# Two-layer modulated transformer with windowed attention, Fourier mixing, pooling mixer and MLPs

A Trainium2 kernel in Tile, and a series of changes to it. Each change is traced through the code, then its result is given.

The kernel runs two transformer layers over 512 tokens of width 1024 and keeps the residual on chip in `HT`, as eight slices of 128 channels. Layer 0 mixes with Fourier and windowed-attention branches, layer 1 with a banded pooling mixer, and each ends in an `mlp`. Most matrix products go through `mm3`, which takes both operands already split into high and low parts and accumulates three TensorE matmuls in a PSUM bank; VectorE, ScalarE and GpSimd do the normalisation, softmax and splitting. `Feed` streams weights through four raw buffers, converts them on demand in `get` or early in `beat`, and `tick` runs deferred jobs, among them those that build the modulation columns `mv`. Every tile comes from a tagged pool with a fixed slot count, and the tracked reads and writes of each tile order the engines.

## The inputs

The reference program's inputs, by name, type and shape:

~~~text
x: float32 [1, 512, 1024]
c: float32 [1, 1024]
ctx: float32 [1, 256, 1024]
c_ctx: float32 [1024]
w_mod: float32 [2, 1024, 6144]
b_mod: float32 [2, 6144]
norm1_g: float32 [2, 1024]
norm2_g: float32 [2, 1024]
w_in_even: float32 [1, 1024, 2048]
w_four: float32 [1, 4, 128, 128]
q_norm_g: float32 [1, 64]
k_norm_g: float32 [1, 64]
rpb: float32 [1, 8, 15, 31]
w_out_even: float32 [1, 1024, 1024]
w_pool: float32 [1, 4, 256, 256]
pool_scale: float32 [1, 1024]
w_mlp1: float32 [2, 1024, 4096]
w_mlp2: float32 [2, 4096, 1024]
~~~

## The kernel

This version passes the check below. Parts that the changes do not touch are left out, as marked.

~~~python
from contextlib import ExitStack
import numpy as np
import concourse.bass as bass
import concourse.tile as tile
from concourse import mybir
from concourse._compat import with_exitstack
F32 = mybir.dt.float32
F32R = mybir.dt.float32r
AF = mybir.ActivationFunctionType
ALU = mybir.AluOpType
AX = mybir.AxisListType
PSUM = bass.MemoryType.PSUM
DRAM = bass.MemoryType.DRAM
P = 128
D = 1024
KT = D // P
N = 512
L = 256
H = 8
HID = 4096
HALF = 256
EPS = 1e-6
NEG = -1.0e30
C_ID = 0
C_ONE = 128
C_MASK = 256
C_W = 400
BANDS = [(0, 0, 120), (112, 120, 232), (224, 232, 344), (336, 344, 456), (384, 456, 512)]
BAND_W = 288
@with_exitstack
def body(ctx: ExitStack, tc: tile.TileContext, x, c, cx, c_ctx, w_mod, b_mod, norm1_g, norm2_g,
# ... lines 32 to 34 left out
    cp = ctx.enter_context(tc.tile_pool(name="cp", bufs=1))
    tp = ctx.enter_context(tc.tile_pool(name="tp", bufs=4))
    pp = ctx.enter_context(tc.tile_pool(name="pp", bufs=1, space=PSUM))
    dp = ctx.enter_context(tc.tile_pool(name="dp", bufs=1, space=DRAM))
    PB = {"s": 3, "t": 2, "m": 3}
    uid = [0]
    def nm(s):
        uid[0] += 1
        return f"{s}_{uid[0]}"
    def small(s, w):
        return cp.tile([P, w], F32, tag=nm("c" + s), name=nm(s))
    def tmp(s, w, bufs=4):
        return tp.tile([P, w], F32, tag=f"{s}{w}", name=nm(s), bufs=bufs)
    def bank(tag, s):
        return pp.tile([P, 512], F32, tag=tag, name=nm(s), bufs=PB[tag])
    class Slots:
        def __init__(self, stack, name, sizes):
            self.p = stack.enter_context(tc.tile_pool(name=name, bufs=1))
            self.sizes = sizes
        def __call__(self, tag, s, dt=F32, shape=(P, 512)):
            return self.p.tile(list(shape), dt, tag=tag, name=nm(s), bufs=self.sizes[tag])
    pe = [0.0]
    jobs = []
    def later(fn, after=0.0):
        jobs.append((pe[0] + after, fn))
    def tick():
        for i, (t, fn) in enumerate(jobs):
            if t <= pe[0]:
                jobs.pop(i)
                fn()
                break
        W.beat()
    def flush():
        while jobs:
            jobs.pop(0)[1]()
    def split(src, hi, lo, eng=None):
        nc.scalar.copy(hi, src)
        (eng or nc.vector).tensor_tensor(lo, src, hi.bitcast(F32), op=ALU.subtract)
    def mm3(ps, lh, ll, rh, rl, start, stop):
        nc.tensor.matmul(ps, lh, rh, start=start, stop=False)
        nc.tensor.matmul(ps, lh, rl, start=False, stop=False)
        nc.tensor.matmul(ps, ll, rh, start=False, stop=stop)
        pe[0] += 3 * ps.shape[-1] / 2400.0
    hp = ctx.enter_context(tc.tile_pool(name="hp", bufs=1))
    HT = hp.tile([P, KT, N], F32, name="h")
    hT = [HT[:, k, :] for k in range(KT)]
    sil = small("sil", 16)
    mv = {}
    class Feed:
        def __init__(self, nr):
            self.nr = nr
            self.raws = Slots(ctx, "wr", {"wr": nr})
            self.items, self.loaded, self.out = [], 0, 0
            self.wait = {"w": [], "m": []}
            self.last, self.gap = 0.0, 2.5
            self.halves, self.ready = [], {}
            self.fin = None
        def pool(self, stack, name, nh):
            self.halves.append([Slots(stack, name, {"wh": nh, "wl": nh}), nh])
        def w(self, key, src, a, b):
            self.items.append(["w", key, src, (P, a, b), None, 0.0])
        def m(self, l, v):
            for k in range(KT):
                src = w_mod[l, P * k:P * (k + 1), D * v:D * (v + 1)].unsqueeze(1)
                yield ["m", (l, v, k), src, (P, 1, D), None, 0.0]
        def load(self, n=None):
            while self.loaded < len(self.items) and self.out < self.nr and (n is None or n > 0):
                it = self.items[self.loaded]
                it[4] = self.raws("wr", "wr", shape=it[3])
                nc.sync.dma_start(it[4], it[2])
                it[5] = pe[0]
                self.wait[it[0]].append(it)
                self.loaded += 1
                self.out += 1
                if n is not None:
                    n -= 1
        def one(self, kind, auto=True, eng=None):
            if not self.wait[kind]:
                return False
            _, key, _, shape, raw, _ = it = self.wait[kind][0]
            if kind == "w":
                room = [h for h in self.halves if h[1] > 0]
                if not room:
                    return False
                h = max(room, key=lambda e: e[1])
                h[1] -= 1
                hi, lo = h[0]("wh", "wh", F32R, shape), h[0]("wl", "wl", F32R, shape)
                split(raw, hi, lo, eng)
                self.ready[key] = (hi, lo, h)
            else:
                self.mac(key, raw)
            it[4] = None
            self.wait[kind].pop(0)
            self.out -= 1
            if auto:
                self.load()
            return True
        def beat(self):
            for kind in ("w", "m"):
                if self.wait[kind] and pe[0] - self.wait[kind][0][5] > 4.0:
                    if kind == "w":
                        self.one("w")
                    elif self.wait["m"][0][1][2] == 0 and self.fin:
                        pass
                    elif pe[0] - self.last > self.gap:
                        self.one("m")
                        self.last = pe[0]
        def get(self, key):
            while key not in self.ready:
                r = self.one("w") or self.one("m")
                assert r, key
            return self.ready[key][0:2]
        def done(self, key):
            self.ready.pop(key)[2][1] += 1
        def mac(self, key, w):
            l, v, k = key
            if k == 0:
                if self.fin:
                    self.finish()
                self.acc = tp.tile([P, D], F32, tag="macc", name=nm("macc"), bufs=1)
                nc.vector.tensor_scalar(self.acc, w[:, 0, :], sil[:, k:k + 1], None, op0=ALU.mult)
            else:
                nc.vector.scalar_tensor_tensor(self.acc, w[:, 0, :], sil[:, k:k + 1], self.acc, op0=ALU.mult, op1=ALU.add)
            if k == KT - 1:
                self.fin = (l, v)
                later(lambda: self.fin == (l, v) and self.finish(), 3.5)
        def finish(self):
            (l, v), self.fin = self.fin, None
            ps = bank("t", "pmv")
            for g in range(4):
                nc.tensor.matmul(ps[32 * g:32 * g + 32, 0:256], ones[:, 0:32], self.acc[:, 256 * g:256 * g + 256],
                                 start=True, stop=True, tile_position=(0, 32 * g))
            ms = tp.tile([P, 256], F32, tag="ms", name=nm("ms"), bufs=2)
            nc.vector.tensor_copy(ms, ps[:, 0:256])
            later(lambda: self.columns(l, v, ms), 1.5)
        def columns(self, l, v, ms):
            pt = bank("t", "pmvt")
            for b in range(2):
                nc.tensor.transpose(pt[:, 128 * b:128 * b + 128], ms[:, 128 * b:128 * b + 128], ident)
            r = small(f"mv{l}{v}", 8)
            nc.vector.tensor_tensor(r.rearrange("p (g b) -> p g b", g=4),
                                    pt[:, 0:256].rearrange("p (b g e) -> p g b e", b=2, g=4)[:, :, :, 0],
                                    bcol(l, v).rearrange("p (g b) -> p g b", g=4), op=ALU.add)
            if v == 4:
                nc.vector.scalar_tensor_tensor(r, r, 1.0, g2col[l], op0=ALU.add, op1=ALU.mult)
            if v == 1:
                nc.vector.scalar_tensor_tensor(r, r, 1.0, g1col[l], op0=ALU.add, op1=ALU.mult)
            if (l, v) == (1, 2):
                nc.vector.tensor_tensor(r, r, psc, op=ALU.mult)
            mv[l, v] = r
    W = Feed(4)
    W.pool(ctx, "wx", 5)
    O = Slots(ctx, "ox", {"o": 10})
    mix = ctx.enter_context(ExitStack())
    A = Slots(mix, "ax", {"a": 22})
    ph1 = mix.enter_context(ExitStack())
    B = Slots(ph1, "bx", {"b": 27, "ft": 1})
    wif = w_in[0].rearrange("(k p) n -> p k n", p=P)
    wof = w_out[0].rearrange("(k p) n -> p k n", p=P)
    def in_piece(name, col, q):
        W.w((name, q), wif[:, 2 * q:2 * q + 2, col:col + 512], 2, 512)
# ... lines 196 to 200 left out
    def some(src, n):
        for _ in range(n):
            if src:
                W.items.append(src.pop(0))
    for q in range(4):
        in_piece("kc", 1024, q)
# ... lines 207 to 224 left out
    kc = cp.tile([P, C_W], F32, name="kc")
    nc.sync.dma_start(kc, kconst)
    ident = kc[:, C_ID:C_ID + P]
    ones = kc[:, C_ONE:C_ONE + P]
    rb = B("b", "rb", shape=(96, P))
    xn = [[B("b", "xn") for _ in range(2)] for _ in range(4)]
# ... lines 231 to 235 left out
    def chunk_load(j):
        res = []
        for q in range(4):
            for v in range(2):
                t = A("a", "wm", shape=(P, 2, 256))
                nc.sync.dma_start(t, w_mod[0, 256 * q:256 * (q + 1), D * v + 256 * j:D * v + 256 * (j + 1)].rearrange(
                    "(k p) n -> p k n", p=P))
                res.append(t)
        return res
    ch = [chunk_load(0)]
    W.load(2)
    ch.append(chunk_load(1))
    W.load(2)
    eps = small("eps", 1)
    nc.vector.memset(eps, EPS)
    sst = B("b", "sst", shape=(P, KT, 32))
    nc.gpsimd.memset(sst, 0.0)
    pc = bank("t", "pcol")
    nc.tensor.transpose(pc[:, 0:32], ra, ident[0:32, 0:32])
# ... lines 255 to 258 left out
    nc.scalar.activation(se, ca[:, 0:16], AF.Exp, scale=-1.0)
    nc.vector.tensor_scalar(se, se, 1.0, None, op0=ALU.add)
    nc.vector.reciprocal(se, se)
    warm = small("warm", 1)
# ... lines 263 to 265 left out
    def rstd_cols(ss, n, w):
        r = tmp("rcol", n)
        nc.scalar.activation(r, ss, AF.Sqrt, bias=eps, scale=1.0 / w)
        nc.vector.reciprocal(r, r)
        return r
    def rows(r, n):
        ps = bank("t", "prow")
        for j in range(n):
            nc.tensor.transpose(ps[:, j * P:(j + 1) * P], r[:, j:j + 1].to_broadcast([P, P]), ident)
        return ps
    def nat_rstd(tiles):
        n = len(tiles)
        ss = tp.tile([P, 2, n], F32, tag=f"ssn{n}", name=nm("ssn"), bufs=1)
        for t in range(n):
            for hf in range(2):
                sq = B("b", "sq")
                nc.scalar.activation(sq, tiles[t][hf], AF.Square, accum_out=ss[:, hf, t:t + 1])
        nc.vector.tensor_tensor(ss[:, 0, :], ss[:, 0, :], ss[:, 1, :], op=ALU.add)
        return rstd_cols(ss[:, 0, :], n, D)
    for t in range(4):
# ... lines 286 to 295 left out
    def bcol(l, v):
        return cb[:, 48 * l + 8 * v:48 * l + 8 * v + 8]
# ... lines 298 to 300 left out
    def make_nt(n):
        for _ in range(n):
            nt.append(B("b", "nt"))
            nc.vector.tensor_tensor(nt[-1], hT[len(nt) - 1], rx, op=ALU.mult)
    make_nt(2)
    md = [cp.tile([P, 2, 2, 2], F32, name=f"md{j}") for j in range(4)]
    def mod_sum(j):
# ... lines 308 to 314 left out
        ms = tp.tile([P, 256], F32, tag="ms", name=nm("ms"), bufs=2)
# ... lines 316 to 329 left out
    def md_cols(k, e):
        t = md[k // 2]
        return t[:, k % 2, 1, e:e + 1], t[:, k % 2, 0, e:e + 1]
    def to_tiles(ap):
        return ap.rearrange("p (i r c) -> p i r c", i=4, r=8)
    def from_grid(ap):
        return ap.rearrange("p (r i c) -> p i r c", r=8, i=4)
    uh, ul = [None] * KT, [None] * KT
    def make_u(k):
        sc, sh = md_cols(k, 0)
        uh[k], ul[k], u = B("b", "uh", F32R), B("b", "ul", F32R), B("b", "u")
        nc.scalar.activation(to_tiles(uh[k]), from_grid(nt[k]), AF.Identity, bias=sh, scale=sc)
        nc.vector.tensor_scalar(to_tiles(u), from_grid(nt[k]), sc, sh, op0=ALU.mult, op1=ALU.add)
        nc.vector.tensor_tensor(ul[k], u, uh[k].bitcast(F32), op=ALU.subtract)
    def u_mm(ps, piece, k, t):
        hi, lo = piece
        ts = slice(t * P, (t + 1) * P)
        mm3(ps, uh[k][:, ts], ul[k][:, ts], hi[:, k % 2, :], lo[:, k % 2, :], k == 0, k == KT - 1)
# ... lines 348 to 350 left out
    def after_mod(j):
        make_u(2 * j)
        if j:
            W.one("w", False)
        make_u(2 * j + 1)
        W.one("w", False)
# ... lines 357 to 361 left out
    make_nt(6)
    def step(j, between=None):
        kp = W.get(("k", j))
        if j == 0:
            for a, b in ((uh, 0), (ul, 0), (uh, 1)):
                for t in range(4):
                    nc.tensor.matmul(kps[t], a[0][:, t * P:(t + 1) * P], kp[b][:, 0, :], start=(a is uh and b == 0),
                                     stop=False)
        else:
            for t in range(4):
                u_mm(kps[t], kp, 2 * j, t)
        if between:
            between(0)
        if j < 3:
            ms = mod_sum(j + 1)
            if j == 0:
                ch.append(chunk_load(3))
        for t in range(4):
            u_mm(kps[t], kp, 2 * j + 1, t)
            if t == 0 and j < 3:
                mod_cols(j + 1, ms)
            if between and t % 2:
                between(1 + t // 2)
        W.done(("k", j))
        vp = W.get(("v", j))
        for k in (2 * j, 2 * j + 1):
            for t in range(2):
                u_mm(vps[t], vp, k, t)
            if between:
                between(3 + k % 2)
        if j < 3:
            after_mod(j + 1)
# ... lines 394 to 417 left out
    def head_squares(pss):
        res = [A("a", "hsq") for _ in pss]
        for sq, ps in zip(res, pss):
            nc.scalar.activation(sq, ps, AF.Square)
        return res
    def head_sums(sqs):
        n = len(sqs)
        ss = tmp("hss", n * H, 2)
        for t, sq in enumerate(sqs):
            nc.vector.tensor_reduce(ss[:, t * H:(t + 1) * H], sq.rearrange("p (h d) -> p h d", h=H), axis=AX.X, op=ALU.add)
        return rstd_cols(ss, n * H, 64)
    def head_rstd(pss):
        return head_sums(head_squares(pss))
    def heads(ap):
        return ap.rearrange("p (h d) -> p h d", d=64)
    def normed(dst, ps, r, t):
        nc.vector.tensor_tensor(heads(dst), heads(ps), r[:, t * H:(t + 1) * H].unsqueeze(2).to_broadcast([P, H, 64]),
                                op=ALU.mult)
# ... lines 436 to 448 left out
    def k_columns(h):
        ps = bank("t", "pkt")
        for t in range(4):
            s = ks[t][h // 4][:, h % 4].rearrange("p a d -> p (a d)")
            nc.tensor.transpose(ps[:, t * P:(t + 1) * P], s.bitcast(F32), ident)
        kT[h] = A("a", "kT", F32R)
        if h % 2:
            nc.vector.tensor_copy(kT[h], ps)
        else:
            nc.scalar.copy(kT[h], ps)
# ... lines 459 to 490 left out
    def uc_b(k2):
        ucl[k2] = B("b", "ucl", F32R, (P, 2, L))
        nc.vector.tensor_tensor(ucl[k2], ucs[k2], uch[k2].bitcast(F32), op=ALU.subtract)
    kss = []
    def context(i):
        if i == 0:
            nc.vector.tensor_copy(rc[:, 0:L], rows(cr, 2)[:, 0:L])
        elif i < 4:
            uc_a(i - 1)
        if i == 3:
            uc_b(0)
            kss.extend(head_squares(kps))
# ... lines 503 to 506 left out
    V = [A("a", "V") for _ in range(4)]
# ... lines 508 to 526 left out
    dtab = dp.tile([8, 16, 15, 48], F32, name="dtab")
# ... lines 528 to 535 left out
    def c_mm(ps, piece, k, t):
        hi, lo = piece
        ts = slice(t * P, (t + 1) * P)
        mm3(ps, uch[k // 2][:, k % 2, ts], ucl[k // 2][:, k % 2, ts], hi[:, k % 2, :], lo[:, k % 2, :], k == 0, k == KT - 1)
    def ctx_proj(name):
        pss = [bank("m", "pj"), bank("m", "pj")]
        for k in range(KT):
            p = W.get((name, k // 2))
            for t in range(2):
                c_mm(pss[t], p, k, t)
            if k % 2:
                W.done((name, k // 2))
            tick()
        return pss
# ... lines 550 to 567 left out
    def channel_tables():
        for dst, e in ((ag, 0), (bg, 1)):
            ps = bank("s", "pab")
            nc.tensor.matmul(ps, ftab[5][:, e * P:(e + 1) * P], w4, start=True, stop=True)
            if e:
                nc.vector.tensor_copy(dst, ps)
            else:
                nc.scalar.copy(dst, ps)
    xoh, xol = [None] * 4, [None] * 4
    def fold(g, ps):
        f, fe, fo = B("b", "f"), B("b", "fe"), B("b", "fo")
        nc.scalar.copy(f.rearrange("p (r i c) -> p r i c", r=8, i=4), ps.rearrange("p (i r c) -> p r i c", i=4, r=8))
        nc.gpsimd.memset(fe[:, 257:384], 0.0)
        nc.gpsimd.memset(fo[:, 0:1], 0.0)
        nc.vector.tensor_tensor(fe[:, 1:256], f[:, 1:256], f[:, 511:256:-1], op=ALU.add)
        nc.vector.tensor_copy(fe[:, 0:257:256], f[:, 0:257:256])
        nc.vector.tensor_tensor(fo[:, 1:256], f[:, 1:256], f[:, 511:256:-1], op=ALU.subtract)
        later(lambda: channels(g, fe, fo), 3.5)
# ... lines 586 to 619 left out
    def bias_load(h, tb):
        for r in range(8):
            nc.sync.dma_start(tb[16 * r:16 * r + 16, 0:384].rearrange("p (k x) -> p k x", k=8), dtab[h, :, 7 - r:15 - r, :])
    def bias_tables(tb, t1, t2):
        for var, (dst, lo, w) in enumerate(((t2[:, 0:256], 16, 32), (t1[:, 0:384], 0, 48), (t2[:, 256:512], 0, 32))):
            nj = w // 16
            mk = kc[:, C_MASK + 48 * var + lo:C_MASK + 48 * var + lo + w]
            nc.gpsimd.tensor_tensor(
                dst.rearrange("p (j r c) -> p j r c", j=nj, r=8),
                tb[:, 0:384].rearrange("p (r x) -> p r x", x=48)[:, :, lo:lo + w].rearrange("p r (j c) -> p j r c", j=nj),
                mk.rearrange("p (j c) -> p j c", j=nj).unsqueeze(2).to_broadcast([P, nj, 8, 16]), op=ALU.add)
        return [t2[:, 0:256], t1[:, 0:384], t1[:, 0:384], t2[:, 256:512]]
    qn = [None] * 4
    tbl = [None] * H
    for t in range(4):
        ps = bank("m", "pq")
        for k in range(KT):
# ... lines 637 to 639 left out
            if k % 2:
                tick()
        if t == 2:
            tb = B("b", "tb")
# ... lines 644 to 651 left out
    WIN = [(0, 256), (0, 384), (128, 512), (256, 512)]
    def out_mm(ps, hf, d, ks, src, c0, c1):
        oh, ol = src
        mm = d % 4
        for k in ks:
            hi, lo = W.get(("o", hf, d // 4, k // 2))
            mm3(ps[:, 0:c1 - c0], hi[:, k % 2, mm * P:(mm + 1) * P], lo[:, k % 2, mm * P:(mm + 1) * P],
                oh[k][:, c0:c1], ol[k][:, c0:c1], k == 0, k == 3)
    def add_h(d, ps, gate, c0, c1, p0=0):
        nc.vector.scalar_tensor_tensor(hT[d][:, c0:c1], ps[:, p0:p0 + c1 - c0], gate[:, d:d + 1], hT[d][:, c0:c1],
                                       op0=ALU.mult, op1=ALU.add)
    todo = list(range(KT))
    def out_fill():
        if todo:
# ... lines 666 to 668 left out
            if d % 4 == 3:
                for q in range(2):
                    W.done(("o", 0, d // 4, q))
            add_h(d, ps, mv[0, 2], 0, N)
            tick()
    W.gap = 1e9
    out_fill()
    out_fill()
    ph1.close()
    C = Slots(mix, "cx", {"q": 6, "qd": 1, "tb": 1, "t1": 2, "t2": 2, "pw": 6, "pc": 3, "pt": 6, "pu": 6, "ov": 1})
    aoh, aol = [None] * 4, [None] * 4
    qh, ql, st, pts, pvs = [None] * H, [None] * H, [None] * H, [None] * H, {}
    def spread(h):
        qd = C("qd", "qd", shape=(P, 4, 2, 64))
        for t in range(4):
            nc.gpsimd.tensor_copy(qd[:, t], qn[t][:, 64 * h:64 * h + 64].unsqueeze(1).to_broadcast([P, 2, 64]))
        return qd
    def q_high(h, qd):
        ps = bank("t", "pqt")
        for t in range(4):
            nc.tensor.transpose(ps[:, t * P:(t + 1) * P], qd[:, t].rearrange("p a d -> p (a d)"), ident)
        qh[h] = C("q", "qh", F32R)
        nc.scalar.activation(qh[h], ps, AF.Copy, scale=qk)
        return ps
    def q_low(h, ps):
        ql[h] = C("q", "ql", F32R)
        nc.vector.scalar_tensor_tensor(ql[h], ps, qk, qh[h].bitcast(F32), op0=ALU.mult, op1=ALU.subtract)
    def score_mm(ps, h, i, keys):
        qs = slice(i * P, (i + 1) * P)
        nc.tensor.matmul(ps, qh[h][:, qs], keys, start=True, stop=False)
        nc.tensor.matmul(ps, ql[h][:, qs], keys, start=False, stop=True)
        pe[0] += 2 * ps.shape[-1] / 2400.0
    def scores(h, a):
        if a == 0:
            st[h] = ([None] * 4, [None] * 2, tmp("ll", 8, 3))
        pw, pcx, ll = st[h]
        m, mc = tmp("m", 2), tmp("mc", 2)
        ps = bank("m" if a else "s", "psc")
        for b in range(2):
            score_mm(ps[:, b * L:(b + 1) * L], h, 2 * a + b, kcT[h])
        nc.vector.tensor_reduce(mc, ps.rearrange("p (b n) -> p b n", b=2), axis=AX.X, op=ALU.max)
        for b in range(2):
            i = 2 * a + b
            lo, hi = WIN[i]
            sw = bank("s", "psw")
            score_mm(sw[:, 0:hi - lo], h, i, kT[h][:, lo:hi])
            pw[i] = C("pw", "Pw", shape=(P, 384))
            nc.vector.tensor_tensor_reduce(pw[i][:, 0:hi - lo], sw[:, 0:hi - lo], tbl[h][i], 1.0, mc[:, b:b + 1],
                                           op0=ALU.add, op1=ALU.max, accum_out=m[:, b:b + 1])
        nc.vector.tensor_scalar(m, m, -1.0, None, op0=ALU.mult)
        return ps, m
    def exps(h, a, ps, m):
        pw, pcx, ll = st[h]
        pcx[a] = C("pc", "Pc", shape=(P, 2, L))
        for b in range(2):
            i = 2 * a + b
            nc.scalar.activation(pcx[a][:, b, :], ps[:, b * L:(b + 1) * L], AF.Exp, bias=m[:, b:b + 1],
                                 accum_out=ll[:, 4 + i:5 + i])
        for b in range(2):
            i = 2 * a + b
            w = WIN[i][1] - WIN[i][0]
            nc.scalar.activation(pw[i][:, 0:w], pw[i][:, 0:w], AF.Exp, bias=m[:, b:b + 1], accum_out=ll[:, i:i + 1])
    def reciprocals(h):
        pw, pcx, ll = st[h]
        rl = tmp("rl", 4, 6)
        nc.vector.tensor_tensor(rl, ll[:, 0:4], ll[:, 4:8], op=ALU.add)
        nc.vector.reciprocal(rl, rl)
        st[h] = (pw, pcx, rl)
    def turned(h, groups):
        pw, pcx, _ = st[h]
        for g in groups:
            ps = bank("s" if g == 4 else "t", "pt")
            col, parts = 0, []
            if g < 2:
                for i in range(4):
                    nc.tensor.transpose(ps[:, i * P:(i + 1) * P], pcx[i // 2][:, i % 2, g * P:(g + 1) * P], ident)
                col, parts = 512, [(4 + g, 0, 0, 512)]
            else:
                for j in ((0, 3), (1,), (2,))[g - 2]:
                    qs = [i for i in range(4) if WIN[i][0] <= j * P < WIN[i][1]]
                    parts.append((j, col, qs[0] * P, len(qs) * P))
                    for i in qs:
                        o = j * P - WIN[i][0]
                        nc.tensor.transpose(ps[:, col:col + P], pw[i][:, o:o + P], ident)
                        col += P
            t = C("pt", "PT") if col == 512 else C("pu", "PT", shape=(P, 384))
            if g < 2:
                nc.scalar.copy(t[:, 0:col], ps[:, 0:col])
            else:
                nc.vector.tensor_copy(t[:, 0:col], ps[:, 0:col])
            pts[h] = (pts[h] or []) + [(t,) + p for p in parts]
    def weighted(p, sel):
        if p not in pvs:
            pvs[p] = bank("m", "pv")
        ps = pvs[p]
        n = len(pts[2 * p])
        for s in sel:
            for hd in range(2):
                h = 2 * p + hd
                t, j, cc, q0, w = pts[h][s]
                vv = V[j] if j < 4 else Vc[j - 4]
                nc.tensor.matmul(ps[64 * hd:64 * hd + 64, q0:q0 + w], vv[:, 64 * h:64 * h + 64], t[:, cc:cc + w],
                                 start=(s == 0), stop=(s == n - 1), tile_position=(0, 64 * hd))
            pe[0] += w * 4 / 2400.0
    def sums(p):
        pr = bank("t", "prl")
        for i in range(4):
            for hd in range(2):
                nc.tensor.matmul(pr[64 * hd:64 * hd + 64, i * P:(i + 1) * P],
                                 st[2 * p + hd][2][:, i:i + 1].to_broadcast([P, 64]), ident, start=True, stop=True,
                                 tile_position=(0, 64 * hd))
        return pr
    def finish(p, pr):
        o = C("ov", "o")
        nc.scalar.copy(o, pr)
        nc.vector.tensor_tensor(o, pvs[p], o, op=ALU.mult)
        aoh[p], aol[p] = O("o", "aoh", F32R), O("o", "aol", F32R)
        split(o.rearrange("p (i r c) -> p r i c", i=4, r=8), *[t.rearrange("p (r i c) -> p r i c", r=8, i=4)
                                                               for t in (aoh[p], aol[p])])
    def tables(h):
        tbh = C("tb", "tb", shape=(P, 384))
        bias_load(h, tbh)
        tbl[h] = bias_tables(tbh, C("t1", "t1", shape=(P, 384)), C("t2", "t2"))
    for h in range(2):
        q_low(h, q_high(h, spread(h)))
    qd = spread(2)
    out_fill()
    for s in range(H + 1):
        if s + 1 < H:
            tables(s + 1)
        if s < H:
            sa = scores(s, 0)
        if s >= 1:
            reciprocals(s - 1)
            turned(s - 1, range(2))
        if s < H:
            exps(s, 0, *sa)
        pr = None
        if s < 3:
            out_fill()
        elif s % 2:
            weighted((s - 3) // 2, range(0, 2))
        else:
            weighted((s - 4) // 2, range(2, 6))
            pr = sums((s - 4) // 2)
        if s >= 1:
            turned(s - 1, range(2, 5))
        if s < H:
            sb = scores(s, 1)
        if s + 2 < H:
            pq = q_high(s + 2, qd)
        if s + 3 < H:
            qd = spread(s + 3)
        if s + 2 < H:
            q_low(s + 2, pq)
        if s < H:
            exps(s, 1, *sb)
        if s == H - 1:
            nc.scalar.activation(warm, eps, AF.Sqrt)
        if pr is not None:
            finish((s - 4) // 2, pr)
        if s >= 3:
            out_fill()
        tick()
    weighted(3, range(0, 2))
    weighted(3, range(2, 6))
    finish(3, sums(3))
    mix.close()
    M = Slots(ctx, "my", {"v": 16, "a": 6, "x": 6, "z": 4, "bd": 1})
    W.pool(ctx, "wy", 3)
    W.gap = 2.5
    def slot_a(s, dt=F32R):
        turn_a.append(turn_a.pop(0))
        return (O("o", s, dt) if turn_a[-1] else M("a", s, dt))
    turn_a = [1, 0, 1, 1, 0, 1, 0, 1, 1, 0, 1, 0, 1, 1, 0, 1]
    def slot_v(s, dt=F32R):
        return M("v", s, dt)
    class Norm:
        def __init__(self, c0, l, v, hi, lo):
            self.c0, self.l, self.v, self.hi, self.lo = c0, l, v, hi, lo
            self.acc, self.sq, self.late = None, None, None
            self.k = 0
        def add(self, d, eng=None):
            src = hT[d][:, self.c0:self.c0 + HALF]
            sq = M("x", "sq")
            nc.scalar.activation(sq[:, 0:HALF], src, AF.Square)
            self.sum_up(eng)
            if self.acc is None:
                self.acc = sq
            else:
                self.sq = sq
        def sum_up(self, eng=None):
            if self.sq is not None:
                (eng or nc.vector).tensor_tensor(self.acc[:, 0:HALF], self.acc[:, 0:HALF], self.sq[:, 0:HALF], op=ALU.add)
                self.sq = None
        def sums(self):
            self.sum_up()
            ps = bank("t", "pss")
            for j in range(2):
                nc.tensor.matmul(ps[:, j:j + 1], self.acc[:, j * P:(j + 1) * P], ones[:, 0:1], start=True, stop=True)
            self.r = rstd_cols(ps[:, 0:2], 2, D)
        def spread(self):
            self.pr = rows(self.r, 2)
        def tile(self, n=1):
            for _ in range(n):
                k = self.k
                if k == KT:
                    return
                self.k += 1
                scale, shift = mv[self.l, self.v], mv[self.l, self.v - 1]
                cs = slice(self.c0, self.c0 + HALF)
                t = M("x", "t")
                nc.vector.scalar_tensor_tensor(t[:, 0:HALF], hT[k][:, cs], scale[:, k:k + 1], self.pr[:, 0:HALF],
                                               op0=ALU.mult, op1=ALU.mult)
                nc.scalar.activation(self.hi[k][:, cs], t[:, 0:HALF], AF.Identity, bias=shift[:, k:k + 1])
                hi = self.hi[k][:, cs].bitcast(F32)
                late, self.late = self.late, None
                if k % 2:
                    u = M("x", "u")
                    nc.gpsimd.tensor_tensor(u[:, 0:HALF], t[:, 0:HALF], hi, op=ALU.subtract)
                    self.late = (k, u)
                else:
                    nc.vector.scalar_tensor_tensor(self.lo[k][:, cs], t[:, 0:HALF], shift[:, k:k + 1], hi,
                                                   op0=ALU.add, op1=ALU.subtract)
                if late:
                    self.low(*late)
                if k == KT - 1 and self.late:
                    self.low(*self.late)
        def low(self, k, u):
            cs = slice(self.c0, self.c0 + HALF)
            nc.scalar.activation(self.lo[k][:, cs], u[:, 0:HALF], AF.Identity, bias=mv[self.l, self.v - 1][:, k:k + 1])
    def half_pieces(hf):
        return (0, HALF) if hf == 0 else (HALF, N)
    def new_norm(l, v, hf, pair):
        return Norm(hf * HALF, l, v, *pair)
    def w1_items(l):
        w1v = w1[l].rearrange("(k p) n -> p k n", p=P)
        w2v = w2[l].rearrange("(c k p) n -> c p k n", p=P, k=KT)
        for c4 in range(4):
            for q in range(4):
                for e in range(2):
                    c0 = c4 * 1024 + q * 256
                    yield ("w1", l, c4, q, e), w1v[:, 4 * e:4 * e + 4, c0:c0 + 256]
            for q in range(4):
                for e in range(2):
                    yield ("w2", l, c4, q, e), w2v[c4, :, 4 * e:4 * e + 4, q * 256:(q + 1) * 256]
# ... lines 915 to 918 left out
            some(mods, 1)
        if l == 0:
            wpv = w_pool[0].rearrange("g (k p) n -> p (g k) n", p=P)
            for g2 in range(2):
                W.w(("wp", g2), wpv[:, 4 * g2:4 * g2 + 4, :], 4, 256)
    pair = ([slot_v("vh") for _ in range(KT)], [slot_v("vl") for _ in range(KT)])
    nA, nB = new_norm(0, 4, 0, pair), new_norm(0, 4, 1, pair)
    for hf, own, other in ((0, nA, None), (1, nB, nA)):
        c0, c1 = half_pieces(hf)
        for d in range(KT):
            ps = bank("m", "pwo")
            out_mm(ps, 1, d, range(4), (aoh, aol), c0, c1)
            if hf and d % 4 == 3:
                for q in range(2):
                    W.done(("o", 1, d // 4, q))
            if other and d >= 1:
                if d == 1:
                    other.sums()
                elif d == 2:
                    other.spread()
                else:
                    other.tile(2)
            add_h(d, ps, mv[0, 2], c0, c1)
            own.add(d, hf and nc.gpsimd)
            if hf == 0:
                tick()
            if d == 6:
                W.gap = 1e9
    def act(ps, slot):
        a, a2 = M("x", "a"), M("x", "a2")
        nc.scalar.activation(a, ps, AF.Relu)
        nc.vector.tensor_tensor(a2, a, a, op=ALU.mult)
        th, tl = slot("ah"), slot("al")
        split(a2, th, tl)
        return th, tl
    def mlp(l, v, slot, nB, tile_done, half_done):
        vh, vl = v
        gate = None
        def w1_mm(ps, c4, q, m, c0, c1):
            for k in range(KT):
                hi, lo = W.get(("w1", l, c4, q, k // 4))
                mm3(ps[:, c0:c1], hi[:, k % 4, m * P:(m + 1) * P], lo[:, k % 4, m * P:(m + 1) * P],
                    vh[k][:, c0:c1], vl[k][:, c0:c1], k == 0, k == KT - 1)
                if k == 3 and c1 == N:
                    tick()
        def w2_mm(ps, c4, q, m, ah, c0, c1):
            for k in range(KT):
                hi, lo = W.get(("w2", l, c4, q, k // 4))
                mm3(ps[:, 0:c1 - c0], hi[:, k % 4, m * P:(m + 1) * P], lo[:, k % 4, m * P:(m + 1) * P],
                    ah[k][0][:, c0:c1], ah[k][1][:, c0:c1], k == 0, k == KT - 1)
                if k == 3:
                    tick()
        def free(name, c4, q):
            for e in range(2):
                W.done((name, l, c4, q, e))
        for c4 in range(4):
            ah = []
            first = 0
            if c4 == 0:
                pss = [bank(tg, "pw1") for tg in ("m", "m", "m", "s")]
                for hf in range(2):
                    c0, c1 = half_pieces(hf)
                    for i in range(4):
                        w1_mm(pss[i], c4, i // 2, i % 2, c0, c1)
                        if hf == 0:
                            if i == 0:
                                nB.sums()
                            elif i == 1:
                                nB.spread()
                                nB.tile(2)
                            else:
                                nB.tile(3)
                        else:
                            ah.append(act(pss[i], slot))
                            if i % 2:
                                free("w1", c4, i // 2)
                            tick()
                        if hf:
                            W.gap = 2.0
                first = 2
            for q in range(first, 4):
                for m in range(2):
                    ps = bank("m", "pw1")
                    w1_mm(ps, c4, q, m, 0, N)
                    ah.append(act(ps, slot))
                    if m:
                        free("w1", c4, q)
                    tick()
            if c4 == 3 and half_done:
                for hf in range(2):
                    c0, c1 = half_pieces(hf)
                    for d in range(KT):
                        ps = bank("m", "pw2")
                        w2_mm(ps, c4, d // 2, d % 2, ah, c0, c1)
                        if hf and d % 2:
                            free("w2", c4, d // 2)
                        half_done(hf, d, ps)
            else:
                for d in range(KT):
                    if c4 == 3 and d == KT - 1:
                        for hf in range(2):
                            c0, c1 = half_pieces(hf)
                            ps = bank("m", "pw2")
                            w2_mm(ps, c4, d // 2, d % 2, ah, c0, c1)
                            add_h(d, ps, mv[l, 5], c0, c1)
                            tile_done(d, c0, c1)
                        break
                    ps = bank("m", "pw2")
                    w2_mm(ps, c4, d // 2, d % 2, ah, 0, N)
                    if d % 2:
                        free("w2", c4, d // 2)
                    add_h(d, ps, mv[l, 5], 0, N)
                    if c4 == 3:
                        tile_done(d, 0, N)
                    tick()
    upair = ([slot_v("uh") for _ in range(KT)], [slot_v("ul") for _ in range(KT)]) if False else None
    mixer = {}
    def half_done(hf, d, ps):
        if hf == 0 and d == 0:
            flush()
            mixer["u"] = ([slot_v("uh") for _ in range(KT)], [slot_v("ul") for _ in range(KT)])
            mixer["n"] = [new_norm(1, 1, i, mixer["u"]) for i in range(2)]
        own, other = mixer["n"][hf], mixer["n"][0] if hf else None
        if other and d >= 1:
            if d == 1:
                other.sums()
            elif d == 2:
                other.spread()
            else:
                other.tile(2)
        add_h(d, ps, mv[0, 5], *half_pieces(hf))
        own.add(d, hf and nc.gpsimd)
        if hf == 0 or d < 3:
            tick()
    mlp(0, pair, slot_a, nB, None, half_done)
    uh_, ul_ = mixer["u"]
    uB = mixer["n"][1]
    bd = M("bd", "bd", shape=(P, 4 * BAND_W))
    nc.sync.dma_start(bd, kband)
    gate = mv[1, 2]
    def z_tile(b):
        t0 = BANDS[b][0]
        z = M("z", "z", shape=(P, D))
        for g2 in range(2):
            ps = bank("s", "pz")
            hi, lo = W.get(("wp", g2))
            for e in range(2):
                g = 2 * g2 + e
                for k in range(2):
                    mm3(ps[:, 256 * e:256 * e + 256], uh_[2 * g + k][:, t0:t0 + P], ul_[2 * g + k][:, t0:t0 + P],
                        hi[:, 2 * e + k, :], lo[:, 2 * e + k, :], k == 0, k == 1)
            nc.scalar.copy(z[:, 512 * g2:512 * g2 + 512], ps)
        return z
    def band(zs, bs, d):
        ps = bank("m", "pb")
        first = BANDS[bs[0]][1]
        g = d // 2
        for b in bs:
            o0, o1 = BANDS[b][1:]
            at = 288 * g + {0: 0, 4: 232}.get(b, 120)
            nc.tensor.matmul(ps[:, o0 - first:o1 - first], zs[b][:, d * P:(d + 1) * P], bd[:, at:at + o1 - o0],
                             start=True, stop=True)
            pe[0] += 0.22
        add_h(d, ps, gate, first, BANDS[bs[-1]][2])
    zs = {}
    pair = ([slot_a("vh") for _ in range(KT)], [slot_a("vl") for _ in range(KT)])
    nA, nB = new_norm(1, 4, 0, pair), new_norm(1, 4, 1, pair)
    zs[0] = z_tile(0)
    uB.sums()
    zs[1] = z_tile(1)
    uB.spread()
    uB.tile(KT)
    for d in range(KT):
        band(zs, (0, 1), d)
    zs[2] = z_tile(2)
    zs[3] = z_tile(3)
    for d in range(KT):
        band(zs, (2,), d)
        nA.add(d, nc.gpsimd)
    zs[4] = z_tile(4)
    for g2 in range(2):
        W.done(("wp", g2))
    nA.sums()
    for d in range(KT):
        band(zs, (3, 4), d)
        if d == 1:
            nA.spread()
        elif d > 1:
            nA.tile(2)
        nB.add(d, nc.gpsimd)
    def emit(d, c0, c1):
        n = (c1 - c0) // P
        ps = bank("t", "pout")
        for t in range(n):
            nc.tensor.transpose(ps[:, t * P:(t + 1) * P], hT[d][:, c0 + t * P:c0 + (t + 1) * P], ident)
        o = M("x", "o")
        if d % 2:
            nc.vector.tensor_copy(o[:, 0:c1 - c0], ps[:, 0:c1 - c0])
        else:
            nc.scalar.copy(o[:, 0:c1 - c0], ps[:, 0:c1 - c0])
        nc.sync.dma_start(out[0, c0:c1, d * P:(d + 1) * P].rearrange("(t p) n -> p t n", p=P),
                          o[:, 0:c1 - c0].rearrange("p (t n) -> p t n", t=n))
    def slot_b(s):
        return slot_v(s)
    mlp(1, pair, slot_b, nB, emit, None)
def _constants():
    kc = np.zeros((P, C_W), np.float64)
# ... lines 1126 to 1156 left out
_INS = ["x", "c", "ctx", "c_ctx", "w_mod", "b_mod", "norm1_g", "norm2_g", "w_in_even", "w_four", "q_norm_g",
        "k_norm_g", "rpb", "w_out_even", "w_pool", "pool_scale", "w_mlp1", "w_mlp2"]
def kernel(**inputs):
    import concourse.bacc as bacc
    from concourse.bass_utils import run_bass_kernel_spmd
    nc = bacc.Bacc("TRN2", target_bir_lowering=False, num_devices=1)
    arrays = {f"in_{n}": np.ascontiguousarray(inputs[n]) for n in _INS}
    arrays.update(_constants())
    args = [nc.dram_tensor(n, a.shape, mybir.dt.from_np(a.dtype), kind="ExternalInput").ap()
            for n, a in arrays.items()]
    args.append(nc.dram_tensor("out", (1, N, D), F32, kind="ExternalOutput").ap())
    with tile.TileContext(nc) as tc:
        body(tc, *args)
    r = run_bass_kernel_spmd(nc, [arrays], core_ids=[0])
    return r.results[0]["out"]
~~~

## The check

Each version is built for the chip and then run in the instruction-level simulator with its race detector on. The run must end, and the outputs must be finite and agree with the reference within bounds. A version can fail by a data race (a PSUM bank conflict among them), a semaphore race, a deadlock, NaN or inf, wrong values, a read of memory that it has not written, or a refusal by the build. The simulator fills memory that was never written with NaN and refuses most reads of bytes that still belong to an earlier tile. Tile gives a tile its slot at its first write; tiles of one tag take their slots in the order in which the code first writes them, while other ready work may be reordered; a deadlock over slots is found when the kernel is built.

## Change 1, to the kernel above

~~~diff
--- before.py
+++ after.py
@@ -89,6 +89,7 @@
             self.last, self.gap = 0.0, 2.5
             self.halves, self.ready = [], {}
             self.fin = None
+            self.hold = False
         def pool(self, stack, name, nh):
             self.halves.append([Slots(stack, name, {"wh": nh, "wl": nh}), nh])
         def w(self, key, src, a, b):
@@ -131,7 +132,7 @@
             return True
         def beat(self):
             for kind in ("w", "m"):
-                if self.wait[kind] and pe[0] - self.wait[kind][0][5] > 4.0:
+                if not self.hold and self.wait[kind] and pe[0] - self.wait[kind][0][5] > 4.0:
                     if kind == "w":
                         self.one("w")
                     elif self.wait["m"][0][1][2] == 0 and self.fin:
@@ -846,7 +847,7 @@
     class Norm:
         def __init__(self, c0, l, v, hi, lo):
             self.c0, self.l, self.v, self.hi, self.lo = c0, l, v, hi, lo
-            self.acc, self.sq, self.late = None, None, None
+            self.acc, self.sq, self.late = None, None, []
             self.k = 0
         def add(self, d, eng=None):
             src = hT[d][:, self.c0:self.c0 + HALF]
@@ -862,10 +863,12 @@
                 (eng or nc.vector).tensor_tensor(self.acc[:, 0:HALF], self.acc[:, 0:HALF], self.sq[:, 0:HALF], op=ALU.add)
                 self.sq = None
         def sums(self):
-            self.sum_up()
+            parts = [t for t in (self.acc, self.sq) if t is not None]
             ps = bank("t", "pss")
             for j in range(2):
-                nc.tensor.matmul(ps[:, j:j + 1], self.acc[:, j * P:(j + 1) * P], ones[:, 0:1], start=True, stop=True)
+                for t in parts:
+                    nc.tensor.matmul(ps[:, j:j + 1], t[:, j * P:(j + 1) * P], ones[:, 0:1], start=(t is parts[0]),
+                                     stop=(t is parts[-1]))
             self.r = rstd_cols(ps[:, 0:2], 2, D)
         def spread(self):
             self.pr = rows(self.r, 2)
@@ -873,7 +876,7 @@
             for _ in range(n):
                 k = self.k
                 if k == KT:
-                    return
+                    break
                 self.k += 1
                 scale, shift = mv[self.l, self.v], mv[self.l, self.v - 1]
                 cs = slice(self.c0, self.c0 + HALF)
@@ -881,22 +884,33 @@
                 nc.vector.scalar_tensor_tensor(t[:, 0:HALF], hT[k][:, cs], scale[:, k:k + 1], self.pr[:, 0:HALF],
                                                op0=ALU.mult, op1=ALU.mult)
                 nc.scalar.activation(self.hi[k][:, cs], t[:, 0:HALF], AF.Identity, bias=shift[:, k:k + 1])
-                hi = self.hi[k][:, cs].bitcast(F32)
-                late, self.late = self.late, None
-                if k % 2:
+                u = None
+                if k % 2 == 0:
                     u = M("x", "u")
-                    nc.gpsimd.tensor_tensor(u[:, 0:HALF], t[:, 0:HALF], hi, op=ALU.subtract)
-                    self.late = (k, u)
+                    nc.gpsimd.tensor_tensor(u[:, 0:HALF], t[:, 0:HALF], self.hi[k][:, cs].bitcast(F32), op=ALU.subtract)
+                self.late.append((k, t, u))
+                self.low(lambda j, u: j <= k - (1 if u is None else 2))
+            if self.k == KT:
+                self.low(lambda j, u: True)
+        def low(self, due):
+            cs = slice(self.c0, self.c0 + HALF)
+            for e in [e for e in self.late if due(e[0], e[2])]:
+                self.late.remove(e)
+                k, t, u = e
+                shift = mv[self.l, self.v - 1][:, k:k + 1]
+                if u is None:
+                    nc.vector.scalar_tensor_tensor(self.lo[k][:, cs], t[:, 0:HALF], shift, self.hi[k][:, cs].bitcast(F32),
+                                                   op0=ALU.add, op1=ALU.subtract)
                 else:
-                    nc.vector.scalar_tensor_tensor(self.lo[k][:, cs], t[:, 0:HALF], shift[:, k:k + 1], hi,
-                                                   op0=ALU.add, op1=ALU.subtract)
-                if late:
-                    self.low(*late)
-                if k == KT - 1 and self.late:
-                    self.low(*self.late)
-        def low(self, k, u):
-            cs = slice(self.c0, self.c0 + HALF)
-            nc.scalar.activation(self.lo[k][:, cs], u[:, 0:HALF], AF.Identity, bias=mv[self.l, self.v - 1][:, k:k + 1])
+                    nc.scalar.activation(self.lo[k][:, cs], u[:, 0:HALF], AF.Identity, bias=shift)
+        def step(self, d):
+            if d == 0:
+                self.sums()
+            elif d == 1:
+                self.spread()
+                self.tile()
+            else:
+                self.tile(2)
     def half_pieces(hf):
         return (0, HALF) if hf == 0 else (HALF, N)
     def new_norm(l, v, hf, pair):
@@ -931,15 +945,10 @@
             if hf and d % 4 == 3:
                 for q in range(2):
                     W.done(("o", 1, d // 4, q))
-            if other and d >= 1:
-                if d == 1:
-                    other.sums()
-                elif d == 2:
-                    other.spread()
-                else:
-                    other.tile(2)
             add_h(d, ps, mv[0, 2], c0, c1)
-            own.add(d, hf and nc.gpsimd)
+            own.add(d, d % 3 == 2 and nc.gpsimd)
+            if other:
+                other.step(d)
             if hf == 0:
                 tick()
             if d == 6:
@@ -1087,14 +1096,14 @@
     uB.sums()
     zs[1] = z_tile(1)
     uB.spread()
-    uB.tile(KT)
     for d in range(KT):
+        uB.tile()
         band(zs, (0, 1), d)
     zs[2] = z_tile(2)
     zs[3] = z_tile(3)
     for d in range(KT):
         band(zs, (2,), d)
-        nA.add(d, nc.gpsimd)
+        nA.add(d, d % 3 == 2 and nc.gpsimd)
     zs[4] = z_tile(4)
     for g2 in range(2):
         W.done(("wp", g2))
@@ -1103,9 +1112,9 @@
         band(zs, (3, 4), d)
         if d == 1:
             nA.spread()
-        elif d > 1:
-            nA.tile(2)
-        nB.add(d, nc.gpsimd)
+        if d >= 1:
+            nA.tile(1 if d == 1 else 2)
+        nB.add(d, d % 3 == 2 and nc.gpsimd)
     def emit(d, c0, c1):
         n = (c1 - c0) // P
         ps = bank("t", "pout")
~~~

The change reworks `Norm`: `late` becomes a list that `low` drains, `sums` adds `acc` and `sq` by accumulating matmuls, `step` issues norm work earlier, `uB.tile` is interleaved with `band`, and an unset `hold` flag is added. Two things are to be checked: whether the six `x` slots suffice for the tiles that `late` and `sq` keep live, and whether `z_tile(2)` reads only finished `uB` columns.

`M` gives tag `x` six slots. While `other` is normalised, `own` keeps `acc` and one `sq`; the matmuls in `other.sums` are the last readers of `other`'s two squares. An even `k` takes `t` and `u`, and its `t` is last read by the `gpsimd` subtraction; an odd `k` keeps only `t`. When `u` of k = 2 is first written, the live tiles are `acc`, `sq`, `u` of 0, `t` of 1, `t` of 2 and `u` of 2, which is six. `low` then drains 0 and 1, since 0 <= 2 - 2 and 1 <= 2 - 1. Later pairs repeat that count, the second `sq` that `own.add` holds for a moment makes at most five, and slots are granted in code order, so six suffice.

`BANDS[2]` starts at 224, so `z_tile(2)` reads columns 224 to 351, with 256 onward written by `uB`. The loop calls `uB.tile()` eight times. The eighth leaves `self.k == KT`, and `self.low(lambda j, u: True)` writes entries 6 and 7 ahead of `z_tile(2)`. The interleaved `band(zs, (0, 1), d)` changes only columns 0 to 231 of `hT[d]`, while `uB.tile` reads 256 onward.

Verdict: it passes the check.

Result: the version passed the check.

## Change 2, on top of change 1

This one passes the check and is taken as given; a later change starts from it.

~~~diff
--- before.py
+++ after.py
@@ -132,7 +132,7 @@
             return True
         def beat(self):
             for kind in ("w", "m"):
-                if not self.hold and self.wait[kind] and pe[0] - self.wait[kind][0][5] > 4.0:
+                if self.wait[kind] and pe[0] - self.wait[kind][0][5] > 4.0:
                     if kind == "w":
                         self.one("w")
                     elif self.wait["m"][0][1][2] == 0 and self.fin:
@@ -1048,17 +1048,12 @@
             mixer["u"] = ([slot_v("uh") for _ in range(KT)], [slot_v("ul") for _ in range(KT)])
             mixer["n"] = [new_norm(1, 1, i, mixer["u"]) for i in range(2)]
         own, other = mixer["n"][hf], mixer["n"][0] if hf else None
-        if other and d >= 1:
-            if d == 1:
-                other.sums()
-            elif d == 2:
-                other.spread()
-            else:
-                other.tile(2)
         add_h(d, ps, mv[0, 5], *half_pieces(hf))
-        own.add(d, hf and nc.gpsimd)
-        if hf == 0 or d < 3:
-            tick()
+        own.add(d, d % 3 == 2 and nc.gpsimd)
+        if other:
+            other.step(d)
+        W.hold = hf == 1 and d < 4
+        tick()
     mlp(0, pair, slot_a, nB, None, half_done)
     uh_, ul_ = mixer["u"]
     uB = mixer["n"][1]
~~~

## Change 3, to the kernel above

~~~diff
--- before.py
+++ after.py
@@ -799,7 +799,6 @@
         if s < H:
             sa = scores(s, 0)
         if s >= 1:
-            reciprocals(s - 1)
             turned(s - 1, range(2))
         if s < H:
             exps(s, 0, *sa)
~~~

The change removes the call `reciprocals(s - 1)` from the attention loop, so `st[h]` keeps the tuple that `scores` made. Two things are to be checked: whether the column that `sums` reads through `st[2 * p + hd][2]` holds the reciprocal of the full softmax total, and whether each of the three `ll` slots is released before the `exps` of a later head must first write it.

`exps` puts the window sum of query block `i` in `ll[:, i:i + 1]` and the context sum in `ll[:, 4 + i:5 + i]`. With the call gone, no line adds the two or inverts them. `st[2 * p + hd][2]` is `ll` itself, so `sums` passes window totals to `finish`, which multiplies by them. That is a fault of value, seen only when the kernel runs; slots are settled earlier, at the build.

`tmp("ll", 8, 3)` gives three slots. The last readers of `ll` for heads 0 and 1 are now the matmuls of `sums(0)`, issued at s = 4; for head 2 they are in `sums(1)`, at s = 6. At s = 3 the first activation of `exps(3, 0)` must write a fourth `ll`, so it waits for `sums(0)`. The `prl` bank of `sums(0)` has tag `t` and must be first written after the two `t` banks of `turned(3, range(2))`. Those transposes read `pcx[0]` of head 3, which that same waiting activation writes. Three slots of three stay held and the circle is closed.

Verdict: it deadlocks.

Result: the version deadlocked.

~~~text
DeadlockException: Deadlock detected!
Tile ll_546_2129 (needed by I-2164, InstActivation from kernel.py::725) is waiting for a slot of tag 'll8' of pool 'tp' (bufs=3); all of that tag's slots are held by ll_446_1780, ll_476_1881, ll_511_2005.
Tile qd_611_2359 (needed by I-2360, InstTensorCopy from kernel.py::684) is waiting for a slot of tag 'qd' of pool 'cx' (bufs=1); all of that tag's slots are held by qd_575_2218.
Tile psw_588_2272 (needed by I-2273, InstMatmult from kernel.py::698) is waiting for a slot of tag 's' of pool 'pp' (bufs=3); all of that tag's slots are held by psc_549_2132, psc_585_2261, psw_586_2267.
Tile tb_654_2506 (needed by I-2507, InstDMACopy from kernel.py::622) is waiting for a slot of tag 'tb' of pool 'cx' (bufs=1); all of that tag's slots are held by tb_620_2396.
[cut]
~~~

## Change 4, on top of change 2

~~~diff
--- before.py
+++ after.py
@@ -132,7 +132,7 @@
             return True
         def beat(self):
             for kind in ("w", "m"):
-                if self.wait[kind] and pe[0] - self.wait[kind][0][5] > 4.0:
+                if not self.hold and self.wait[kind] and pe[0] - self.wait[kind][0][5] > 4.0:
                     if kind == "w":
                         self.one("w")
                     elif self.wait["m"][0][1][2] == 0 and self.fin:
@@ -876,7 +876,7 @@
             for _ in range(n):
                 k = self.k
                 if k == KT:
-                    break
+                    return
                 self.k += 1
                 scale, shift = mv[self.l, self.v], mv[self.l, self.v - 1]
                 cs = slice(self.c0, self.c0 + HALF)
~~~

The change makes `beat` skip its work while `W.hold` is set, and makes `tile` return rather than break when `self.k` equals `KT`. Two things are to be checked: whether every weight piece and `mv` entry is available when read although `beat` is skipped under `hold`, and whether every entry of `late` reaches `low` for each sequence of `tile` calls, so that all of `lo` is written.

`self.hold` starts as `False`, and after that only `half_done` assigns it, which `mlp(0, ...)` reaches at c4 == 3. Weight pieces do not need `beat`: `get` calls `self.one("w") or self.one("m")` until its key is ready. Up to c4 == 3 of the first `mlp`, then, `beat` skips nothing because of `hold`, and what decides lies before that.

In the loop that calls `out_mm(ps, 1, ...)`, `other.step(d)` does k = 0 at d == 1, then 1 and 2, 3 and 4, 5 and 6. At d == 5, `tile(2)` does k = 7. There entry 6, which has a `u`, fails 6 <= 5, and entry 7 fails 7 <= 6. The second pass finds `k == KT` and returns, past `self.low(lambda j, u: True)`; d == 6 and d == 7 return in their first pass. So `nA` never writes `lo[6]` and `lo[7]`.

`mlp` begins with `w1_mm` for hf == 0, i == 0. At k = 6 the second matmul of `mm3` reads `vl[6][:, 0:256]`. The other writer of `vl[6]`, `nB.tile`, is first called at i == 1, so this read has no write in front of it.

Verdict: it reads memory that it has not written, or goes out of bounds.

Result: the version read memory that it had not written, or went out of bounds.

~~~text
RuntimeError: Attempt to read data for sbuf tensor vl_757_2846 (id: 567) accessed memory that's potentially conflicting with
  - kT_241_967 (line 55, id: 207)
~~~
